# Two-layer trunk: gated recurrence, attention, pooling and feed-forward over 256 tokens

A Trainium2 kernel in Tile, and a series of changes to it. Each change is traced through the code, then its result is given.

The kernel runs two layers over 256 tokens of width 1024, with weights streamed in chunks through `dma_chunk`, split by `split_chunk` into a high and a low float32r part, and multiplied in three passes by `mm3`. The main code issues the projections into four PSUM banks of tag "g", while `hgrn_task`, `attn_task` and `pool_task` are generators that `background` advances, two at a time, at each `step_end`. Their tiles come from shared tags: ten "h" slots, seven "w", four "m" and four PSUM banks of tag "t". The scheduler derives all semaphores from the tile accesses, and `finish` forces the remaining instructions of one kind of task to be issued at a given point in the code. Large activations take single slots such as "s4" to "s8", which later tiles of the layer reuse.

## The inputs

The reference program's inputs, by name, type and shape:

~~~text
x: float32 [1, 256, 1024]
p: float32 [2, 1, 256, 256]
w_in: float32 [2, 1024, 13824]
pool_w: float32 [2, 4, 256, 256]
pool_scale: float32 [2, 1024]
w_branch_a: float32 [2, 1024, 1024]
w_branch_b: float32 [2, 512, 1024]
w_branch_c: float32 [2, 1024, 1024]
hgrn_lb_logits: float32 [2, 2048]
hgrn_norm_w: float32 [2, 1024]
w_out: float32 [2, 1024, 1024]
ln1_g: float32 [2, 1024]
ln1_b: float32 [2, 1024]
w_ffn_gate: float32 [2, 1024, 2816]
w_ffn_up: float32 [2, 1024, 2816]
w_ffn_down: float32 [2, 2816, 1024]
w_ple_proj: float32 [2, 256, 1024]
w_ple_gate: float32 [2, 1024, 1024]
ln2_g: float32 [2, 1024]
ln2_b: float32 [2, 1024]
~~~

## The kernel

This version passes the check below.

~~~python
from contextlib import ExitStack
import concourse.bass as bass
import concourse.tile as tile
from concourse import mybir
from concourse.masks import make_identity
from concourse._compat import with_exitstack
F32 = mybir.dt.float32
F32R = mybir.dt.float32r
I32 = mybir.dt.int32
AF = mybir.ActivationFunctionType
ALU = mybir.AluOpType
AX = mybir.AxisListType
P = 128
D = 1024
S = 256
KD = D // P
DEPTH = 2
ALPHA = (2 * DEPTH) ** 0.25
LN_EPS = 1e-5
RMS_EPS = 1e-6
FFN = 2816
NF = FFN // P
HEADS = 12
DH_SCALE = 128.0 ** -0.5
C_A, C_QA, C_KA, C_VA, C_QH, C_IH, C_FF, C_FB, C_GH, C_GATE = (
    0, 1024, 2560, 4096, 5632, 6656, 7680, 8704, 9728, 10752)
K_DIST = 0
K_MASK = K_DIST + 1024
K_TRIF = K_MASK + 544
K_TRIB = K_TRIF + 64
K_EDGE = K_TRIB + 64
K_END = K_EDGE + 4 * 16
def slope(h):
    return 2.0 ** (-8.0 * (h + 1) / HEADS)
def constants():
    import numpy as np
    c = np.zeros((P, K_END), np.float32)
    tok = np.zeros(S, np.int64)
    for t in range(S):
        tok[(t % 2) * 128 + t // 2] = t
    rat = slope(4) / slope(0)
    dist = np.full((P, 2, 512), 1e30, np.float64)
    for qt in range(2):
        q = tok[qt * P:(qt + 1) * P][:, None]
        k = tok[None, :]
        off = np.abs(q - k)
        dist[:, qt, 0:256] = np.where(off <= 64, off, 1e30)
        k = tok[qt * P:(qt + 1) * P][None, :]
        off = np.abs(q - k)
        dist[:, qt, 256:384] = np.where((off % 4 == 0) & (off <= 256), off * rat, 1e30)
        dist[:, qt, 384:512] = np.where((off % 16 == 0) & (off <= 1024), off * rat * rat, 1e30)
    c[:, K_DIST:K_DIST + 1024] = dist.reshape(P, 1024)
    c[:, K_MASK:K_MASK + 544:32] = 1.0
    row = (np.arange(P) % 64)[:, None]
    col = np.arange(64)[None, :]
    c[:, K_TRIF:K_TRIF + 64] = row <= col
    c[:, K_TRIB:K_TRIB + 64] = row >= col
    for g in range(4):
        w = 2 << g
        h = w // 2
        for t in range(h):
            c[:, K_EDGE + 16 * g + t] = w / (t + h)
        for i, t in enumerate(range(S - h + 1, S)):
            c[:, K_EDGE + 16 * g + 8 + i] = w / (S - t + h)
    return c
@with_exitstack
def trunk(ctx: ExitStack, tc: tile.TileContext, x, p, w_in, pool_w, pool_scale, w_branch_a,
          w_branch_b, w_branch_c, hgrn_lb_logits, hgrn_norm_w, w_out, ln1_g, ln1_b, w_ffn_gate,
          w_ffn_up, w_ffn_down, w_ple_proj, w_ple_gate, ln2_g, ln2_b, consts, out):
    nc = tc.nc
    V, A, PE, G = nc.vector, nc.scalar, nc.tensor, nc.gpsimd
    cst = ctx.enter_context(tc.tile_pool(name="cst", bufs=1))
    sl = ctx.enter_context(tc.tile_pool(name="sl", bufs=1))
    wp = ctx.enter_context(tc.tile_pool(name="wp", bufs=3))
    tp = ctx.enter_context(tc.tile_pool(name="tp", bufs=1))
    sm = ctx.enter_context(tc.tile_pool(name="sm", bufs=4))
    psg = ctx.enter_context(tc.tile_pool(name="psg", bufs=4, space=bass.MemoryType.PSUM))
    pst = ctx.enter_context(tc.tile_pool(name="pst", bufs=4, space=bass.MemoryType.PSUM))
    def slot(tag, shape, dt=F32):
        return sl.tile(shape, dt, tag=tag, name=tag)
    def work(shape, dt=F32):
        return tp.tile(shape, dt, tag="w", bufs=7, name="w")
    def misc(shape, dt=F32):
        return tp.tile(shape, dt, tag="m", bufs=4, name="m")
    def half2k(shape, dt=F32):
        return tp.tile(shape, dt, tag="h", bufs=10, name="h")
    def small(shape, tag):
        return sm.tile(shape, F32, tag=tag, name=tag)
    def gbank():
        return psg.tile([P, 512], F32, tag="g", name="g")
    def tbank():
        return pst.tile([P, 512], F32, tag="t", name="t")
    def f(ap):
        return ap.bitcast(F32)
    ident = cst.tile([P, P], F32, name="ident")
    make_identity(nc, ident)
    xt = slot("x", [P, 2, D])
    def load_x(t):
        for hf in range(2):
            cs = slice(512 * hf, 512 * hf + 512)
            nc.sync.dma_start(out=xt[:, t, cs], in_=x[0, t * P:(t + 1) * P, cs])
    chunks = []
    def cols(w, c0):
        chunks.append((w[:, c0:c0 + 256].rearrange("(k p) c -> p k c", p=P), 8))
    def blk(w, r0, c0):
        chunks.append((w[r0:r0 + 512, c0:c0 + 512].rearrange("(k p) c -> p k c", p=P), 4))
    def rws(w, r0):
        chunks.append((w[r0:r0 + 256, :].rearrange("(k p) c -> p k c", p=P), 2))
    for l in range(DEPTH):
        for c0 in (C_IH, C_IH + 512, C_GH, C_GH + 512):
            blk(w_in[l], 0, c0)
            blk(w_in[l], 512, c0)
        for hp in range(4):
            for c0 in (C_QH, C_FF, C_FB):
                cols(w_in[l], c0 + 256 * hp)
        for c0 in (C_VA, C_VA + 512, C_VA + 1024):
            blk(w_in[l], 0, c0)
            blk(w_in[l], 512, c0)
        for jp in range(2):
            for c0 in (C_QA, C_KA):
                for g in range(3):
                    cols(w_in[l], c0 + 512 * g + 256 * jp)
        for g in range(4):
            cols(w_in[l], C_A + 256 * g)
        for c in range(4):
            cols(w_in[l], C_GATE + 2048 + 256 * c)
            cols(w_branch_c[l], 256 * c)
        chunks.append((pool_w[l].rearrange("g (k p) c -> p (g k) c", p=P), 8))
        for c in range(2):
            blk(w_branch_b[l], 0, 512 * c)
            cols(w_in[l], C_GATE + 1024 + 512 * c)
            cols(w_in[l], C_GATE + 1024 + 512 * c + 256)
        for c in range(4):
            cols(w_in[l], C_GATE + 256 * c)
            cols(w_branch_a[l], 256 * c)
        for c in range(4):
            rws(w_out[l], 256 * c)
        rws(w_ple_proj[l], 0)
        for c in range(2):
            blk(w_ple_gate[l], 0, 512 * c)
            blk(w_ple_gate[l], 512, 512 * c)
        for c in range(NF // 2):
            cols(w_ffn_gate[l], 256 * c)
            cols(w_ffn_up[l], 256 * c)
        for c in range(NF // 2):
            rws(w_ffn_down[l], 256 * c)
    NCH = len(chunks)
    raw, split = {}, {}
    pos = {"dma": 0, "split": 0, "use": 0}
    def pieces(i, k):
        n = {0: 4, 1: 2}.get(i, 1)
        return [slice(j * k // n, (j + 1) * k // n) for j in range(n)]
    def dma_chunk():
        i = pos["dma"]
        if i >= NCH:
            return
        src, k = chunks[i]
        t = wp.tile([P, k, 2048 // k], F32, tag="raw", name="raw")
        for ks in pieces(i, k):
            nc.sync.dma_start(out=t[:, ks, :], in_=src[:, ks, :])
        raw[i] = t
        pos["dma"] += 1
    def split_chunk():
        i = pos["split"]
        if i >= NCH:
            return
        k = chunks[i][1]
        t = raw.pop(i)
        hi = wp.tile([P, k, 2048 // k], F32R, tag="whi", name="whi")
        lo = wp.tile([P, k, 2048 // k], F32R, tag="wlo", name="wlo")
        for ks in pieces(i, k):
            A.activation(out=hi[:, ks, :], in_=t[:, ks, :], func=AF.Copy)
            V.tensor_tensor(out=lo[:, ks, :], in0=t[:, ks, :], in1=f(hi[:, ks, :]), op=ALU.subtract)
        split[i] = (hi, lo)
        pos["split"] += 1
        dma_chunk()
    def use_chunk():
        i = pos["use"]
        pos["use"] += 1
        return split.pop(i)
    tasks = []
    busy = []
    def background(budget=3000, width=2):
        slept = set()
        while budget > 0:
            act = [t for t in tasks[:width] if id(t) not in slept]
            if not act:
                return
            t = act[0]
            try:
                c = next(t[1])
                if c is None:
                    slept.add(id(t))
                else:
                    budget -= c
            except StopIteration:
                tasks.remove(t)
    def finish(kind):
        while any(t[0] == kind for t in tasks):
            background(10 ** 9)
    def step_end():
        split_chunk()
        background()
    def mm3(ps, a, b, first, last):
        (ah, al), (bh, bl) = a, b
        PE.matmul(ps, lhsT=ah, rhs=bh, start=first, stop=False)
        PE.matmul(ps, lhsT=ah, rhs=bl, start=False, stop=False)
        PE.matmul(ps, lhsT=al, rhs=bh, start=False, stop=last)
    def gemm_cols(w, act, ps, nk=8, m0=0, nm=2):
        for m in range(nm):
            for k in range(nk):
                ms = slice((m0 + m) * P, (m0 + m + 1) * P)
                mm3(ps[:, m * S:(m + 1) * S], (w[0][:, k, ms], w[1][:, k, ms]),
                    act(k), k == 0, k == nk - 1)
    def xk(k):
        return xh[:, k, :], xl[:, k, :]
    def xtok(k, t):
        return xh[:, k, t * P:(t + 1) * P], xl[:, k, t * P:(t + 1) * P]
    def xperm(k, t):
        return xh[:, k, t:S:2], xl[:, k, t:S:2]
    def gemm_tok(ws, act, evac):
        for t in range(2):
            ps = gbank()
            for k in range(KD):
                w = ws[k // 4]
                mm3(ps, act(k, t), (w[0][:, k % 4, :], w[1][:, k % 4, :]), k == 0, k == KD - 1)
            evac(t, ps)
    def tok_block(act, evac):
        ws = [use_chunk(), use_chunk()]
        gemm_tok(ws, act, evac)
        step_end()
        step_end()
    def split_to(hi, lo, src, scale=None):
        if scale is None:
            A.activation(out=hi, in_=src, func=AF.Copy)
            V.tensor_tensor(out=lo, in0=src, in1=f(hi), op=ALU.subtract)
        else:
            A.activation(out=hi, in_=src, func=AF.Copy, scale=scale)
            V.scalar_tensor_tensor(out=lo, in0=src, scalar=scale, in1=f(hi), op0=ALU.mult, op1=ALU.subtract)
    def rsqrt(out, v, n):
        y = small([P, n], "rs_y")
        G.tensor_tensor(out=y, in0=v, in1=mhalf.to_broadcast([P, n]) if n > 1 else mhalf, op=ALU.pow)
        t = small([P, n], "rs_t")
        V.tensor_tensor(out=t, in0=y, in1=y, op=ALU.mult)
        V.tensor_tensor(out=t, in0=t, in1=v, op=ALU.mult)
        V.tensor_scalar(out=t, in0=t, scalar1=-0.5, scalar2=1.5, op0=ALU.mult, op1=ALU.add)
        V.tensor_tensor(out=out, in0=t, in1=y, op=ALU.mult)
    def transpose_x(t, hf):
        ps = tbank()
        for k in range(4):
            PE.transpose(ps[:, k * P:(k + 1) * P], xt[:, t, (4 * hf + k) * P:(4 * hf + k + 1) * P], ident)
        v = ps.rearrange("p (k t) -> p k t", t=P)
        split_to(xh[:, 4 * hf:4 * hf + 4, t * P:(t + 1) * P],
                 xl[:, 4 * hf:4 * hf + 4, t * P:(t + 1) * P], v)
    def layer_norm(t, gb, ress, then):
        st = small([P, 2, 6], "ln_st")
        for hf, (base, scale, ps) in enumerate(ress):
            dst = xt[:, t, 512 * hf:512 * hf + 512]
            if scale is None:
                V.tensor_tensor(out=dst, in0=base, in1=ps, op=ALU.add)
            else:
                V.scalar_tensor_tensor(out=dst, in0=base, scalar=scale, in1=ps, op0=ALU.mult, op1=ALU.add)
            V.bn_stats(out=st[:, hf, :], in_=dst)
        mv = small([P, 2], "ln_mv")
        V.bn_aggr(out=mv, in_=st)
        ve = small([P, 1], "ln_ve")
        V.tensor_scalar(out=ve, in0=mv[:, 1:2], scalar1=LN_EPS, scalar2=None, op0=ALU.add)
        r = small([P, 1], "ln_r")
        rsqrt(r, ve, 1)
        for hf in range(2):
            cs = slice(512 * hf, 512 * hf + 512)
            V.scalar_tensor_tensor(out=xt[:, t, cs], in0=xt[:, t, cs], scalar=mv[:, 0:1], in1=gb[:, 0, cs],
                                   op0=ALU.subtract, op1=ALU.mult)
            V.scalar_tensor_tensor(out=xt[:, t, cs], in0=xt[:, t, cs], scalar=r, in1=gb[:, 1, cs],
                                   op0=ALU.mult, op1=ALU.add)
            then(t, hf)
    def load_gb(tag, g, b):
        t = slot(tag, [P, 2, D])
        nc.scalar.dma_start(out=t[:, 0, :], in_=g[None, :].to_broadcast([P, D]))
        nc.scalar.dma_start(out=t[:, 1, :], in_=b[None, :].to_broadcast([P, D]))
        return t
    def hgrn_task(l, hp, q, ff, kf, fb, kb, vt, gt, oh, ol):
        F, B = attF, attB
        while busy:
            yield None
        busy.append(hp)
        dg = None
        smask = kc[:, K_MASK:K_MASK + 512]
        emask = kc[:, K_MASK + 1:K_MASK + 513]
        def c32(a):
            return a.rearrange("p (h b c u) -> p (h b) c u", h=2, c=2, u=32)
        def c4(a):
            return a.rearrange("p (h b c u) -> p h b c u", h=2, c=2, u=32)
        for d in range(2):
            fwd = d == 0
            e, la = (0, 1) if fwd else (1, 0)
            ft, kt = (ff, kf) if fwd else (fb, kb)
            f0 = ft[:, 1:513]
            Ct, Rt, inv = work([P, 512]), work([P, 512]), work([P, 512])
            if fwd:
                V.tensor_tensor_scan(out=Ct, data0=smask, data1=f0, initial=0.0, op0=ALU.max, op1=ALU.mult)
                yield 600
                V.tensor_tensor_scan(out=Rt[:, ::-1], data0=ft[:, 2:514][:, ::-1], data1=emask[:, ::-1],
                                     initial=0.0, op0=ALU.mult, op1=ALU.max)
            else:
                V.tensor_tensor_scan(out=Ct[:, ::-1], data0=emask[:, ::-1], data1=f0[:, ::-1],
                                     initial=0.0, op0=ALU.max, op1=ALU.mult)
                yield 600
                V.tensor_tensor_scan(out=Rt, data0=ft[:, 0:512], data1=smask, initial=0.0,
                                     op0=ALU.mult, op1=ALU.max)
            yield 600
            C, R, I, q3, k3 = c32(Ct), c32(Rt), c32(inv), c32(q), c32(kt)
            V.reciprocal(out=I[:, :, e, :], in_=R[:, :, e, :])
            yield 1670
            V.reciprocal(out=I[:, :, la, :], in_=C[:, :, la, :])
            yield 1670
            QI, KI = work([P, 512]), work([P, 512])
            q2, k2 = c32(QI), c32(KI)
            V.tensor_tensor(out=q2[:, :, e, :], in0=q3[:, :, e, :], in1=I[:, :, e, :], op=ALU.mult)
            V.tensor_tensor(out=q2[:, :, la, :], in0=q3[:, :, la, :], in1=C[:, :, la, :], op=ALU.mult)
            yield 660
            V.tensor_tensor(out=k2[:, :, e, :], in0=k3[:, :, e, :], in1=R[:, :, e, :], op=ALU.mult)
            V.tensor_tensor(out=k2[:, :, la, :], in0=k3[:, :, la, :], in1=I[:, :, la, :], op=ALU.mult)
            yield 660
            u = 31 if fwd else 0
            tot = c4(Ct)[:, :, :, :, u:u + 1]
            QL = work([P, 2, 5, 64])
            KL = work([P, 2, 5, 64])
            qb = range(1, 4) if fwd else range(0, 3)
            kb_ = range(0, 3) if fwd else range(1, 4)
            for L, blks, src, intra, own, far, fac in (
                    (QL, qb, q, QI, e, la, Ct), (KL, kb_, kt, KI, la, e, Rt)):
                for h in range(2):
                    b0 = blks[0]
                    cs = slice(h * S + 64 * b0, h * S + 64 * b0 + 192)
                    dst = L[:, h, 0:5:2, :].rearrange("p b (c u) -> p b c u", u=32)
                    def v(a):
                        return a[:, cs].rearrange("p (b c u) -> p b c u", c=2, u=32)
                    V.tensor_tensor(out=dst[:, :, own, :], in0=v(src)[:, :, own, :],
                                    in1=v(fac)[:, :, own, :], op=ALU.mult)
                    V.tensor_tensor(out=dst[:, :, far, :], in0=v(intra)[:, :, far, :],
                                    in1=tot[:, h, b0:b0 + 3, own, :].to_broadcast([P, 3, 32]), op=ALU.mult)
                    yield 400
            t64 = small([P, 2, 4, 1], "t64")
            V.tensor_tensor(out=t64, in0=tot[:, :, :, 0, :], in1=tot[:, :, :, 1, :], op=ALU.mult)
            for L, lo_side, sc in ((QL, not fwd, 2 if fwd else 1), (KL, fwd, 1 if fwd else 2)):
                s_pos, d_pos = (0, 1) if lo_side else (4, 3)
                V.tensor_tensor(out=L[:, :, d_pos, :], in0=L[:, :, s_pos, :],
                                in1=t64[:, :, sc, :].to_broadcast([P, 2, 64]), op=ALU.mult)
            yield 500
            yield None
            if dg is None:
                dg = tbank()
            for h in range(2):
                for b in range(4):
                    cs = slice(h * S + 64 * b, h * S + 64 * b + 64)
                    po, co = 64 * (b % 2), d * S + (2 * h + b // 2) * 64
                    PE.matmul(dg[po:po + 64, co:co + 64], lhsT=KI[:, cs], rhs=QI[:, cs], start=True, stop=True)
            if d == 0:
                cr, lg = tbank(), tbank()
            for h in range(2):
                for t in range(2):
                    po = 0 if fwd else 64
                    co = (2 * h + t) * 64
                    PE.matmul(cr[po:po + 64, co:co + 64], lhsT=KL[:, h, 4 * t, :], rhs=QL[:, h, 4 * t, :],
                              start=True, stop=True)
                qp = QL[:, h, 2:4, :] if fwd else QL[:, h, 1:3, :]
                kp = KL[:, h, 1:3, :] if fwd else KL[:, h, 2:4, :]
                co = (2 * h + d) * P
                PE.matmul(lg[:, co:co + P], lhsT=kp.rearrange("p b u -> p (b u)"),
                          rhs=qp.rearrange("p b u -> p (b u)"), start=True, stop=True)
            if d == 1:
                busy.clear()
            yield None
        for d, t, k in ((0, F, K_TRIF), (1, B, K_TRIB)):
            V.copy_predicated(out=t, mask=kc[:, k:k + 64].bitcast(I32)[:, None, :].to_broadcast([P, 4, 64]),
                              data=dg[:, d * S:(d + 1) * S].rearrange("p (g c) -> p g c", c=64))
            yield 330
        at = misc([P, 4, P])
        al = misc([P, 4, P])
        for hf in range(2):
            r = slice(64 * hf, 64 * hf + 64)
            A.activation(out=at[r, :, 64 * (1 - hf):64 * (1 - hf) + 64],
                         in_=cr[r, 0:256].rearrange("p (g c) -> p g c", c=64), func=AF.Copy)
            V.tensor_tensor(out=at[r, :, 64 * hf:64 * hf + 64], in0=F[r], in1=B[r], op=ALU.add)
        A.activation(out=al, in_=lg.rearrange("p (g c) -> p g c", c=P), func=AF.Copy)
        yield 660
        yield None
        po = tbank()
        for t in range(2):
            for h in range(2):
                hs = slice((2 * hp + h) * P, (2 * hp + h + 1) * P)
                o = po[:, (2 * t + h) * P:(2 * t + h + 1) * P]
                PE.matmul(o, lhsT=at[:, 2 * h + t, :], rhs=vt[:, t, hs], start=True, stop=False)
                PE.matmul(o, lhsT=al[:, 2 * h + 1 - t, :], rhs=vt[:, 1 - t, hs], start=False, stop=True)
        yield None
        ms = small([P, 4], "ms")
        sq = misc([P, 512])
        for i in range(4):
            A.activation(out=sq[:, i * P:(i + 1) * P], in_=po[:, i * P:(i + 1) * P], func=AF.Square,
                         accum_out=ms[:, i:i + 1])
        V.tensor_scalar(out=ms, in0=ms, scalar1=1.0 / P, scalar2=RMS_EPS, op0=ALU.mult, op1=ALU.add)
        r = small([P, 4], "rms")
        rsqrt(r, ms, 4)
        yield 700
        for t in range(2):
            for h in range(2):
                hs = slice((2 * hp + h) * P, (2 * hp + h + 1) * P)
                i = 2 * t + h
                V.scalar_tensor_tensor(out=gt[:, t, hs], in0=po[:, i * P:(i + 1) * P], scalar=r[:, i:i + 1],
                                       in1=gt[:, t, hs], op0=ALU.mult, op1=ALU.mult)
            yield 400
        yield None
        pt = tbank()
        for h in range(2):
            hs = slice((2 * hp + h) * P, (2 * hp + h + 1) * P)
            for t in range(2):
                PE.transpose(pt[:, h * S + t * P:h * S + (t + 1) * P], gt[:, t, hs], ident)
        yield None
        for h in range(2):
            k = 2 * hp + h
            nw = vec[:, 16 + 8 * l + k:17 + 8 * l + k]
            split_to(oh[:, k, :], ol[:, k, :], pt[:, h * S:(h + 1) * S], nw)
            yield 330
    def attn_task(j, qs, ks, va, vb, ob):
        hh = j % 2
        sj = slope(j)
        po = None
        for t in range(2):
            ts_ = slice(hh * S + t * P, hh * S + (t + 1) * P)
            ps = tbank()
            PE.matmul(ps[:, 0:256], lhsT=qs[0][:, ts_], rhs=ks[0][:, hh * S:(hh + 1) * S], start=True, stop=True)
            PE.matmul(ps[:, 256:384], lhsT=qs[1][:, ts_], rhs=ks[1][:, ts_], start=True, stop=True)
            PE.matmul(ps[:, 384:512], lhsT=qs[2][:, ts_], rhs=ks[2][:, ts_], start=True, stop=True)
            yield None
            sc = misc([P, 512])
            mx = small([P, 1], "mx")
            V.tensor_tensor_reduce(out=sc, in0=ps, in1=kc[:, K_DIST + 512 * t:K_DIST + 512 * t + 512],
                                   scale=sj, scalar=-3.0e38, op0=ALU.subtract, op1=ALU.max, accum_out=mx)
            nm = small([P, 1], "nm")
            V.tensor_scalar(out=nm, in0=mx, scalar1=-1.0, scalar2=None, op0=ALU.mult)
            den = small([P, 1], "den")
            A.activation(out=sc, in_=sc, func=AF.Exp, bias=nm, accum_out=den)
            yield 900
            rd = small([P, 1], "rd")
            V.reciprocal(out=rd, in_=den)
            V.tensor_scalar(out=sc, in0=sc, scalar1=rd, scalar2=None, op0=ALU.mult)
            yield 500
            yield None
            pp = tbank()
            for i in range(4):
                PE.transpose(pp[:, i * P:(i + 1) * P], sc[:, i * P:(i + 1) * P], ident)
            pt = misc([P, 512])
            A.activation(out=pt, in_=pp, func=AF.Copy)
            yield None
            if po is None:
                po = tbank()
            o = po[:, t * P:(t + 1) * P]
            js = slice(j * P, (j + 1) * P)
            PE.matmul(o, lhsT=va[:, 0, js], rhs=pt[:, 0:P], start=True, stop=False)
            PE.matmul(o, lhsT=va[:, 1, js], rhs=pt[:, P:2 * P], start=False, stop=False)
            PE.matmul(o, lhsT=va[:, t, 512 + j * P:512 + (j + 1) * P], rhs=pt[:, 2 * P:3 * P], start=False, stop=False)
            PE.matmul(o, lhsT=vb[:, t, js], rhs=pt[:, 3 * P:4 * P], start=False, stop=True)
        yield None
        src = po[:, 0:S].rearrange("p (r i) -> p r i", r=2)
        def nat(a):
            return a.rearrange("p (i r) -> p r i", r=2)
        split_to(nat(ob[:, 0, j, :]), nat(ob[:, 1, j, :]), src)
        yield 330
    def pool_task(g, a, mix):
        while busy or any(t[0] == "attn1" for t in tasks):
            yield None
        busy.append(g)
        w = 2 << g
        h = w // 2
        cur = a
        lo = 0
        n = 272
        for s in range(g + 1):
            nxt = work([P, 2, 272])
            sh = 1 if s == 0 else 1 << (s - 1)
            l2 = lo + sh
            r2 = n if s == 0 else n - sh
            right = 0 if s == 0 else sh
            V.tensor_tensor(out=nxt[:, :, l2:r2], in0=cur[:, :, l2 - sh:r2 - sh],
                            in1=cur[:, :, l2 + right:r2 + right], op=ALU.add)
            cur, lo, n = nxt, l2, r2
            yield 620
        ed = kc[:, K_EDGE + 16 * g:K_EDGE + 16 * g + 16]
        V.tensor_tensor(out=cur[:, :, 8:8 + h], in0=cur[:, :, 8:8 + h],
                        in1=ed[:, None, 0:h].to_broadcast([P, 2, h]), op=ALU.mult)
        if h > 1:
            V.tensor_tensor(out=cur[:, :, 265 - h:264], in0=cur[:, :, 265 - h:264],
                            in1=ed[:, None, 8:7 + h].to_broadcast([P, 2, h - 1]), op=ALU.mult)
        V.scalar_tensor_tensor(out=a[:, :, 8:264], in0=cur[:, :, 8:264], scalar=1.0 / w, in1=a[:, :, 8:264],
                               op0=ALU.mult, op1=ALU.subtract)
        busy.clear()
        yield 850
        mh, ml = half2k([P, 2, S], F32R), half2k([P, 2, S], F32R)
        split_to(mh, ml, a[:, :, 8:264])
        mix[g] = (mh, ml)
        yield 600
    xh, xl = slot("xh", [P, KD, S], F32R), slot("xl", [P, KD, S], F32R)
    load_x(0)
    dma_chunk()
    load_x(1)
    dma_chunk()
    dma_chunk()
    for hf in range(2):
        transpose_x(0, hf)
    split_chunk()
    split_chunk()
    for hf in range(2):
        transpose_x(1, hf)
    split_chunk()
    kc = cst.tile([P, K_END], F32, name="kc")
    nc.sync.dma_start(out=kc, in_=consts)
    rows = tp.tile([64, P], F32, tag="h", bufs=10, name="rows")
    for i, src in enumerate((pool_scale, hgrn_norm_w)):
        nc.sync.dma_start(out=rows[16 * i:16 * i + 16, :], in_=src.rearrange("l (k p) -> (l k) p", p=P))
    nc.sync.dma_start(out=rows[32:64, :], in_=hgrn_lb_logits.rearrange("l (k p) -> (l k) p", p=P))
    psc = tbank()
    PE.transpose(psc[:, 0:64], rows, ident[0:64, 0:64])
    vec = cst.tile([P, 64], F32, name="vec")
    V.tensor_copy(out=vec, in_=psc[:, 0:64])
    lbm = cst.tile([P, 16], F32, name="lbm")
    lbe = cst.tile([P, 2, 16], F32, name="lbe")
    lbd = cst.tile([P, 16], F32, name="lbd")
    lb = cst.tile([P, 16], F32, name="lb")
    omlb = cst.tile([P, 16], F32, name="omlb")
    mhalf = cst.tile([P, 1], F32, name="mhalf")
    V.memset(mhalf, -0.5)
    V.tensor_tensor(out=lbm, in0=vec[:, 32:48], in1=vec[:, 48:64], op=ALU.max)
    for l in range(2):
        V.tensor_tensor(out=lbe[:, l, :], in0=vec[:, 32 + 16 * l:48 + 16 * l], in1=lbm, op=ALU.subtract)
    A.activation(out=lbe, in_=lbe, func=AF.Exp)
    V.tensor_tensor(out=lbd, in0=lbe[:, 0, :], in1=lbe[:, 1, :], op=ALU.add)
    V.reciprocal(out=lbd, in_=lbd)
    for l in range(2):
        V.tensor_tensor(out=lbe[:, l, :], in0=lbe[:, l, :], in1=lbd, op=ALU.mult)
    V.tensor_tensor(out=lb, in0=lbe[:, 0, :], in1=lbe[:, 1, :], op=ALU.add)
    V.tensor_tensor(out=lb, in0=lb, in1=lbe[:, 0, :], op=ALU.subtract)
    V.tensor_scalar(out=omlb, in0=lb, scalar1=-1.0, scalar2=1.0, op0=ALU.mult, op1=ALU.add)
    attF = cst.tile([P, 4, 64], F32, name="attF")
    attB = cst.tile([P, 4, 64], F32, name="attB")
    G.memset(attF, 0.0)
    G.memset(attB, 0.0)
    for l in range(DEPTH):
        vt = slot("s4", [P, 2, D])
        gt = slot("s5", [P, 2, D])
        for hf in range(2):
            def ev(t, ps):
                A.activation(out=vt[:, t, 512 * hf:512 * hf + 512], in_=ps, func=AF.Copy)
            tok_block(xtok, ev)
        for hf in range(2):
            def ev(t, ps):
                s = misc([P, 512])
                A.activation(out=s, in_=ps, func=AF.Sigmoid)
                V.tensor_tensor(out=gt[:, t, 512 * hf:512 * hf + 512], in0=ps, in1=s, op=ALU.mult)
            tok_block(xtok, ev)
        oh, ol = slot("sa", [P, KD, S], F32R), slot("sb", [P, KD, S], F32R)
        for hp in range(4):
            q = half2k([P, 512])
            ps = gbank()
            gemm_cols(use_chunk(), xk, ps)
            A.activation(out=q, in_=ps, func=AF.Sigmoid)
            V.tensor_tensor(out=q, in0=q, in1=ps, op=ALU.mult)
            step_end()
            fk = []
            for d in range(2):
                ft, kt = half2k([P, 514]), half2k([P, 512])
                ps = gbank()
                gemm_cols(use_chunk(), xk, ps)
                A.activation(out=ft[:, 1:513], in_=ps, func=AF.Sigmoid)
                V.tensor_scalar(out=ft[:, 0:514:513], in0=ft[:, 1:513:511], scalar1=1.0, scalar2=1.0,
                                op0=ALU.max, op1=ALU.min)
                A.activation(out=kt, in_=ps, func=AF.Sigmoid, scale=-1.0)
                if l > 0:
                    for h in range(2):
                        i = 8 * d + 2 * hp + h
                        V.tensor_scalar(out=ft[:, 1 + h * S:1 + (h + 1) * S], in0=ft[:, 1 + h * S:1 + (h + 1) * S],
                                        scalar1=omlb[:, i:i + 1], scalar2=lb[:, i:i + 1], op0=ALU.mult, op1=ALU.add)
                        V.tensor_scalar(out=kt[:, h * S:(h + 1) * S], in0=kt[:, h * S:(h + 1) * S],
                                        scalar1=omlb[:, i:i + 1], scalar2=None, op0=ALU.mult)
                fk += [ft, kt]
                if d == 1:
                    tasks.append(("hgrn", hgrn_task(l, hp, q, *fk, vt, gt, oh, ol)))
                step_end()
        va = slot("s6", [P, 2, D])
        vb = slot("s7", [P, 2, 512])
        for c in range(3):
            def ev(t, ps):
                dst = va[:, t, 512 * c:512 * c + 512] if c < 2 else vb[:, t, :]
                A.activation(out=dst, in_=ps, func=AF.Copy)
            tok_block(xperm, ev)
        ob = slot("s8", [P, 2, 4, S], F32R)
        for jp in range(2):
            qk = []
            for i in range(6):
                ps = gbank()
                gemm_cols(use_chunk(), xk, ps)
                if jp == 1 and i == 4:
                    finish("attn0")
                t = half2k([P, 512])
                for h in range(2):
                    A.activation(out=t[:, h * S:(h + 1) * S].rearrange("p (r i) -> p r i", r=2),
                                 in_=ps[:, h * S:(h + 1) * S].rearrange("p (i r) -> p r i", r=2),
                                 func=AF.Copy, scale=DH_SCALE / slope(2 * jp + h) if i < 3 else 1.0)
                qk.append(t)
                if i == 5:
                    for h in range(2):
                        tasks.append((f"attn{jp}", attn_task(2 * jp + h, qk[0:3], qk[3:6], va, vb, ob)))
                step_end()
        mix = {}
        for g in range(4):
            ps = gbank()
            gemm_cols(use_chunk(), xk, ps)
            a = half2k([P, 2, 272])
            A.activation(out=a[:, :, 8:264], in_=ps.rearrange("p (m t) -> p m t", t=S), func=AF.Copy)
            for c0 in (0, 264):
                V.tensor_scalar(out=a[:, :, c0:c0 + 8], in0=a[:, :, 8:16], scalar1=0.0, scalar2=0.0,
                                op0=ALU.max, op1=ALU.min)
            tasks.append(("pool", pool_task(g, a, mix)))
            step_end()
        finish("hgrn")
        mg = slot("s4", [P, KD, S])
        def gate(ps):
            s = misc([P, 512])
            A.activation(out=s, in_=ps, func=AF.Tanh, scale=0.5)
            return s
        def merge(s, y, c, first):
            dst = mg[:, 2 * c:2 * c + 2, :].rearrange("p m t -> p (m t)")
            if first:
                V.scalar_tensor_tensor(out=dst, in0=s, scalar=1.0, in1=y, op0=ALU.add, op1=ALU.mult)
            else:
                V.scalar_tensor_tensor(out=s, in0=s, scalar=1.0, in1=y, op0=ALU.add, op1=ALU.mult)
                V.tensor_tensor(out=dst, in0=dst, in1=s, op=ALU.add)
        for c in range(4):
            ps = gbank()
            gemm_cols(use_chunk(), xk, ps)
            s = gate(ps)
            step_end()
            ps = gbank()
            gemm_cols(use_chunk(), lambda k: (oh[:, k, :], ol[:, k, :]), ps)
            merge(s, ps, c, True)
            step_end()
        finish("attn1")
        finish("pool")
        ph, pl_ = slot("s6", [P, KD, S], F32R), slot("s5", [P, KD, S], F32R)
        w = use_chunk()
        for g in range(4):
            ps = gbank()
            mh, ml = mix[g]
            for m in range(2):
                for k in range(2):
                    ms = slice(m * P, (m + 1) * P)
                    mm3(ps[:, m * S:(m + 1) * S], (w[0][:, 2 * g + k, ms], w[1][:, 2 * g + k, ms]),
                        (mh[:, k, :], ml[:, k, :]), k == 0, k == 1)
                i = 2 * g + m
                split_to(ph[:, i, :], pl_[:, i, :], ps[:, m * S:(m + 1) * S], vec[:, 8 * l + i:8 * l + i + 1])
        step_end()
        for c in range(2):
            pb = [gbank(), gbank()]
            w = use_chunk()
            for i in range(2):
                gemm_cols(w, lambda k: (ob[:, 0, k, :], ob[:, 1, k, :]), pb[i], nk=4, m0=2 * i)
            step_end()
            for i in range(2):
                ps = gbank()
                gemm_cols(use_chunk(), xk, ps)
                merge(gate(ps), pb[i], 2 * c + i, False)
                step_end()
        mh, ml = None, None
        for c in range(4):
            ps = gbank()
            gemm_cols(use_chunk(), xk, ps)
            s = gate(ps)
            step_end()
            ps = gbank()
            gemm_cols(use_chunk(), lambda k: (ph[:, k, :], pl_[:, k, :]), ps)
            merge(s, ps, c, False)
            if mh is None:
                mh, ml = slot("sa", [P, KD, S], F32R), slot("sb", [P, KD, S], F32R)
            ks = slice(2 * c, 2 * c + 2)
            A.activation(out=mh[:, ks, :], in_=mg[:, ks, :], func=AF.Copy, scale=0.5)
            V.scalar_tensor_tensor(out=ml[:, ks, :], in0=mg[:, ks, :], scalar=0.5, in1=f(mh[:, ks, :]),
                                   op0=ALU.mult, op1=ALU.subtract)
            step_end()
        pT = slot("s7", [P, 2, S])
        nc.scalar.dma_start(out=pT, in_=p[l, 0].rearrange("(t p) c -> p t c", p=P))
        tpp = slot("s8", [P, 2, 2, S], F32R)
        tph, tpl = tpp[:, 0], tpp[:, 1]
        ps = tbank()
        for k in range(2):
            for t in range(2):
                PE.transpose(ps[:, k * S + t * P:k * S + (t + 1) * P], pT[:, t, k * P:(k + 1) * P], ident)
        split_to(tph.rearrange("p k t -> p (k t)"), tpl.rearrange("p k t -> p (k t)"), ps)
        gb = load_gb("s5", ln1_g[l], ln1_b[l])
        def rows_gemm(n, late, act, base):
            banks = [[gbank(), gbank()], [gbank(), gbank()]]
            held = []
            def part(i, w, t, hfs=(0, 1)):
                for hf in hfs:
                    cs = slice(512 * hf, 512 * hf + 512)
                    for k in range(2):
                        mm3(banks[t][hf], act(2 * i + k, t), (w[0][:, k, cs], w[1][:, k, cs]),
                            i == 0 and k == 0, i == n - 1 and k == 1)
            for i in range(n):
                w = use_chunk()
                if i < n - late:
                    part(i, w, 0)
                    part(i, w, 1)
                    step_end()
                else:
                    held.append((i, w))
            for t in range(2):
                for hf in range(2):
                    for i, w in held:
                        part(i, w, t, (hf,))
                base(t, banks[t])
            for _ in held:
                step_end()
        xh, xl = slot("xh", [P, KD, S], F32R), slot("xl", [P, KD, S], F32R)
        def ln1(t, b):
            layer_norm(t, gb, [(xt[:, t, 512 * hf:512 * hf + 512], ALPHA, b[hf]) for hf in range(2)], transpose_x)
        rows_gemm(4, 2, lambda k, t: (mh[:, k, t * P:(t + 1) * P], ml[:, k, t * P:(t + 1) * P]), ln1)
        pl2 = slot("s6", [P, 2, D])
        w = use_chunk()
        for t in range(2):
            for hf in range(2):
                ps = gbank()
                cs = slice(512 * hf, 512 * hf + 512)
                for k in range(2):
                    tk = slice(t * P, (t + 1) * P)
                    mm3(ps, (tph[:, k, tk], tpl[:, k, tk]), (w[0][:, k, cs], w[1][:, k, cs]), k == 0, k == 1)
                A.activation(out=pl2[:, t, cs], in_=ps, func=AF.Copy, scale=0.5)
        step_end()
        for hf in range(2):
            cs = slice(512 * hf, 512 * hf + 512)
            def ev(t, ps):
                s = gate(ps)
                V.scalar_tensor_tensor(out=s, in0=s, scalar=1.0, in1=pl2[:, t, cs], op0=ALU.add, op1=ALU.mult)
                V.scalar_tensor_tensor(out=xt[:, t, cs], in0=xt[:, t, cs], scalar=ALPHA, in1=s,
                                       op0=ALU.mult, op1=ALU.add)
            tok_block(xtok, ev)
        hs = [slot(tag, [P, 2, 4, S], F32R) for tag in ("sa", "sb", "s4", "s5", "s8")]
        hs.append(slot("s7", [P, 2, 2, S], F32R))
        for c in range(NF // 2):
            pg, pu = gbank(), gbank()
            gemm_cols(use_chunk(), xk, pg)
            s = misc([P, 2, S])
            A.activation(out=s, in_=pg.rearrange("p (m t) -> p m t", t=S), func=AF.Silu)
            step_end()
            gemm_cols(use_chunk(), xk, pu)
            V.tensor_tensor(out=s, in0=s, in1=pu.rearrange("p (m t) -> p m t", t=S), op=ALU.mult)
            i = 2 * (c % 2)
            split_to(hs[c // 2][:, 0, i:i + 2, :], hs[c // 2][:, 1, i:i + 2, :], s)
            step_end()
        gb = load_gb("s6", ln2_g[l], ln2_b[l])
        xh, xl = slot("xh", [P, KD, S], F32R), slot("xl", [P, KD, S], F32R)
        last = l == DEPTH - 1
        def store(t, hf):
            cs = slice(512 * hf, 512 * hf + 512)
            nc.sync.dma_start(out=out[0, t * P:(t + 1) * P, cs], in_=xt[:, t, cs])
        def ln2(t, b):
            layer_norm(t, gb, [(xt[:, t, 512 * hf:512 * hf + 512], None, b[hf]) for hf in range(2)],
                       store if last else transpose_x)
        def hact(k, t):
            a = hs[k // 4]
            tk = slice(t * P, (t + 1) * P)
            return a[:, 0, k % 4, tk], a[:, 1, k % 4, tk]
        rows_gemm(NF // 2, 3, hact, ln2)
_INS = ['x', 'p', 'w_in', 'pool_w', 'pool_scale', 'w_branch_a', 'w_branch_b', 'w_branch_c',
        'hgrn_lb_logits', 'hgrn_norm_w', 'w_out', 'ln1_g', 'ln1_b', 'w_ffn_gate', 'w_ffn_up',
        'w_ffn_down', 'w_ple_proj', 'w_ple_gate', 'ln2_g', 'ln2_b']
_OUTS = [((1, S, D), 'float32')]
def kernel(**inputs):
    import numpy as _np
    import concourse.bacc as _bacc
    import concourse.tile as _tile
    from concourse import mybir as _mybir
    from concourse.bass_utils import run_bass_kernel_spmd as _run
    nc = _bacc.Bacc("TRN2", target_bir_lowering=False, num_devices=1)
    arrays, args = {}, []
    given = {name: inputs[name] for name in _INS}
    given["consts"] = constants()
    for name, a in given.items():
        a = _np.ascontiguousarray(a)
        arrays[f"in_{name}_dram"] = a
        args.append(nc.dram_tensor(f"in_{name}_dram", a.shape, _mybir.dt.from_np(a.dtype), kind="ExternalInput").ap())
    for i, (shape, dtype) in enumerate(_OUTS):
        dt = _mybir.dt.from_np(_np.dtype(dtype))
        args.append(nc.dram_tensor(f"out_{i}_dram", shape, dt, kind="ExternalOutput").ap())
    with _tile.TileContext(nc) as tc:
        trunk(tc, *args)
    r = _run(nc, [arrays], core_ids=[0])
    got = tuple(r.results[0][f"out_{i}_dram"] for i in range(len(_OUTS)))
    return got[0]
~~~

## The check

Each version is built for the chip and then run in the instruction-level simulator with its race detector on. The run must end, and the outputs must be finite and agree with the reference within bounds. A version can fail by a data race (a PSUM bank conflict among them), a semaphore race, a deadlock, NaN or inf, wrong values, a read of memory that it has not written, or a refusal by the build. The simulator fills memory that was never written with NaN and refuses most reads of bytes that still belong to an earlier tile. Tile gives a tile its slot at its first write; tiles of one tag take their slots in the order in which the code first writes them, while other ready work may be reordered; a deadlock over slots is found when the kernel is built.

## Change 1, to the kernel above

This one passes the check and is taken as given; some later changes start from it.

~~~diff
--- before.py
+++ after.py
@@ -514,11 +514,11 @@
         transpose_x(1, hf)
     split_chunk()
     kc = cst.tile([P, K_END], F32, name="kc")
-    nc.sync.dma_start(out=kc, in_=consts)
+    nc.gpsimd.dma_start(out=kc, in_=consts)
     rows = tp.tile([64, P], F32, tag="h", bufs=10, name="rows")
     for i, src in enumerate((pool_scale, hgrn_norm_w)):
-        nc.sync.dma_start(out=rows[16 * i:16 * i + 16, :], in_=src.rearrange("l (k p) -> (l k) p", p=P))
-    nc.sync.dma_start(out=rows[32:64, :], in_=hgrn_lb_logits.rearrange("l (k p) -> (l k) p", p=P))
+        nc.gpsimd.dma_start(out=rows[16 * i:16 * i + 16, :], in_=src.rearrange("l (k p) -> (l k) p", p=P))
+    nc.gpsimd.dma_start(out=rows[32:64, :], in_=hgrn_lb_logits.rearrange("l (k p) -> (l k) p", p=P))
     psc = tbank()
     PE.transpose(psc[:, 0:64], rows, ident[0:64, 0:64])
     vec = cst.tile([P, 64], F32, name="vec")
~~~

## Change 2, on top of change 1

This one passes the check and is taken as given; some later changes start from it.

~~~diff
--- before.py
+++ after.py
@@ -468,7 +468,7 @@
         split_to(nat(ob[:, 0, j, :]), nat(ob[:, 1, j, :]), src)
         yield 330
     def pool_task(g, a, mix):
-        while busy or any(t[0] == "attn1" for t in tasks):
+        while busy:
             yield None
         busy.append(g)
         w = 2 << g
~~~

## Change 3, on top of change 2

~~~diff
--- before.py
+++ after.py
@@ -569,11 +569,10 @@
             fk = []
             for d in range(2):
                 ft, kt = half2k([P, 514]), half2k([P, 512])
+                V.memset(ft[:, 0:514:513], 1.0)
                 ps = gbank()
                 gemm_cols(use_chunk(), xk, ps)
                 A.activation(out=ft[:, 1:513], in_=ps, func=AF.Sigmoid)
-                V.tensor_scalar(out=ft[:, 0:514:513], in0=ft[:, 1:513:511], scalar1=1.0, scalar2=1.0,
-                                op0=ALU.max, op1=ALU.min)
                 A.activation(out=kt, in_=ps, func=AF.Sigmoid, scale=-1.0)
                 if l > 0:
                     for h in range(2):
@@ -599,8 +598,6 @@
             for i in range(6):
                 ps = gbank()
                 gemm_cols(use_chunk(), xk, ps)
-                if jp == 1 and i == 4:
-                    finish("attn0")
                 t = half2k([P, 512])
                 for h in range(2):
                     A.activation(out=t[:, h * S:(h + 1) * S].rearrange("p (r i) -> p r i", r=2),
@@ -609,17 +606,16 @@
                 qk.append(t)
                 if i == 5:
                     for h in range(2):
-                        tasks.append((f"attn{jp}", attn_task(2 * jp + h, qk[0:3], qk[3:6], va, vb, ob)))
+                        tasks.append(("attn", attn_task(2 * jp + h, qk[0:3], qk[3:6], va, vb, ob)))
                 step_end()
         mix = {}
         for g in range(4):
             ps = gbank()
             gemm_cols(use_chunk(), xk, ps)
             a = half2k([P, 2, 272])
+            V.memset(a[:, :, 0:8], 0.0)
+            V.memset(a[:, :, 264:272], 0.0)
             A.activation(out=a[:, :, 8:264], in_=ps.rearrange("p (m t) -> p m t", t=S), func=AF.Copy)
-            for c0 in (0, 264):
-                V.tensor_scalar(out=a[:, :, c0:c0 + 8], in0=a[:, :, 8:16], scalar1=0.0, scalar2=0.0,
-                                op0=ALU.max, op1=ALU.min)
             tasks.append(("pool", pool_task(g, a, mix)))
             step_end()
         finish("hgrn")
@@ -644,7 +640,7 @@
             gemm_cols(use_chunk(), lambda k: (oh[:, k, :], ol[:, k, :]), ps)
             merge(s, ps, c, True)
             step_end()
-        finish("attn1")
+        finish("attn")
         finish("pool")
         ph, pl_ = slot("s6", [P, KD, S], F32R), slot("s5", [P, KD, S], F32R)
         w = use_chunk()
@@ -686,10 +682,9 @@
             V.scalar_tensor_tensor(out=ml[:, ks, :], in0=mg[:, ks, :], scalar=0.5, in1=f(mh[:, ks, :]),
                                    op0=ALU.mult, op1=ALU.subtract)
             step_end()
-        pT = slot("s7", [P, 2, S])
+        pT = half2k([P, 2, S])
         nc.scalar.dma_start(out=pT, in_=p[l, 0].rearrange("(t p) c -> p t c", p=P))
-        tpp = slot("s8", [P, 2, 2, S], F32R)
-        tph, tpl = tpp[:, 0], tpp[:, 1]
+        tph, tpl = half2k([P, 2, S], F32R), half2k([P, 2, S], F32R)
         ps = tbank()
         for k in range(2):
             for t in range(2):
~~~

The change presets the edges of `ft` and `a` by memset, drops `finish("attn0")`, names all attention tasks "attn", and moves `pT`, `tph` and `tpl` to `half2k`. Two things are to be checked: whether every tag "h" tile can get its slot from readers that do not wait on it, and whether the memsets cover every edge column that the scans and `pool_task` read.

Tag "h" has ten slots, filled by six `qk` tiles of `jp == 0` and four of `jp == 1`; the fifth needs one of the first six. Tasks j = 0 and j = 1 both read all six, up to their `t = 1` scores. `background` runs two tasks, and the fourth `hgrn_task`, with two passes of 7960 units and eight sleeps, leaves only in `finish("hgrn")`. There j = 1 gets its first turn and issues its `t = 0` scores alone.

Its `sc` must follow the first `s` of `gate` in tag "m", and that `s` needs a "g" bank. All four are held by the fifth and sixth `qk` and by g = 0 and g = 1, which empty only into "h" tiles from the waiting one on. So `s`, `sc`, the `pp` that reads `sc`, and the `t = 1` scores never come, and no "h" slot is freed.

The memsets do cover columns 0 and 513 of `ft`, and 0 to 7 and 264 to 271 of `a`.

Verdict: it deadlocks.

Result: the version deadlocked.

~~~text
DeadlockException: Deadlock detected!
Tile h_2428 (needed by I-2429, InstActivation from kernel.py::603) is waiting for a slot of tag 'h' (without tag= or offset=, a tile's tag is its name) of pool 'tp' (bufs=10); all of that tag's slots are held by h_1650, h_1727, h_1821, h_1891, h_1967, h_2031, h_2110, h_2187, h_2264, h_2358.
Tile g_2681 (needed by I-2682, InstMatmult from kernel.py::206) is waiting for a slot of tag 'g' (without tag= or offset=, a tile's tag is its name) of pool 'psg' (bufs=4); all of that tag's slots are held by g_2379, g_2455, g_2523, g_2606.
Tile whi_2734 (needed by I-2736, InstActivation from kernel.py::172) is waiting for a slot of tag 'whi' (without tag= or offset=, a tile's tag is its name) of pool 'wp' (bufs=3); all of that tag's slots are held by whi_2507, whi_2576, whi_2659.
[cut]
~~~

## Change 4, on top of change 1

~~~diff
--- before.py
+++ after.py
@@ -572,8 +572,6 @@
                 ps = gbank()
                 gemm_cols(use_chunk(), xk, ps)
                 A.activation(out=ft[:, 1:513], in_=ps, func=AF.Sigmoid)
-                V.tensor_scalar(out=ft[:, 0:514:513], in0=ft[:, 1:513:511], scalar1=1.0, scalar2=1.0,
-                                op0=ALU.max, op1=ALU.min)
                 A.activation(out=kt, in_=ps, func=AF.Sigmoid, scale=-1.0)
                 if l > 0:
                     for h in range(2):
@@ -599,8 +597,6 @@
             for i in range(6):
                 ps = gbank()
                 gemm_cols(use_chunk(), xk, ps)
-                if jp == 1 and i == 4:
-                    finish("attn0")
                 t = half2k([P, 512])
                 for h in range(2):
                     A.activation(out=t[:, h * S:(h + 1) * S].rearrange("p (r i) -> p r i", r=2),
~~~

The change removes the `V.tensor_scalar` that writes columns 0 and 513 of `ft`, and the `finish("attn0")` call before the fifth `qk` tile of the second pair. Two things are to be checked: whether each column of `ft` that the `Rt` scans read has been written in that tile, and whether the later `qk` tiles can get tag "h" slots from `attn_task` readers still queued.

`A.activation(out=ft[:, 1:513], ...)` writes columns 1 to 512 of `ft`, and the scaling for `l > 0` stays inside them. The forward `Rt` scan reads `ft[:, 2:514]` and the backward one `ft[:, 0:512]`, so columns 513 and 0 are read with no writer. That fault belongs to the run; the slots fail first, when the kernel is built.

Tag "h" has ten slots, filled by six `qk` tiles of `jp == 0` and four of `jp == 1`; the fifth waits. Tasks j = 0 and j = 1 read all six up to their `t = 1` scores. `background` runs two tasks, and the fourth `hgrn_task` leaves only in `finish("hgrn")`, where j = 1 first runs and issues its `t = 0` scores alone.

Its `sc` must follow the first `s` of `gate` in tag "m", and that `s` needs a "g" bank. The fifth and sixth `qk` and g = 0 and g = 1 hold all four, and empty only into "h" tiles from the waiting one on. So `s`, `sc`, `pp` and the `t = 1` scores never come.

Verdict: it deadlocks.

Result: the version deadlocked.

~~~text
DeadlockException: Deadlock detected!
Tile s7_4409 (needed by I-4410, InstDMACopy from kernel.py::686) is waiting for a slot of tag 's7' (without tag= or offset=, a tile's tag is its name) of pool 'sl' (bufs=1); all of that tag's slots are held by s7_1287.
Tile h_2420 (needed by I-2421, InstActivation from kernel.py::602) is waiting for a slot of tag 'h' (without tag= or offset=, a tile's tag is its name) of pool 'tp' (bufs=10); all of that tag's slots are held by h_1642, h_1719, h_1813, h_1883, h_1959, h_2023, h_2102, h_2179, h_2256, h_2350.
Tile g_2673 (needed by I-2674, InstMatmult from kernel.py::206) is waiting for a slot of tag 'g' (without tag= or offset=, a tile's tag is its name) of pool 'psg' (bufs=4); all of that tag's slots are held by g_2371, g_2447, g_2515, g_2598.
[cut]
~~~

## Change 5, on top of change 2

~~~diff
--- before.py
+++ after.py
@@ -599,8 +599,6 @@
             for i in range(6):
                 ps = gbank()
                 gemm_cols(use_chunk(), xk, ps)
-                if jp == 1 and i == 4:
-                    finish("attn0")
                 t = half2k([P, 512])
                 for h in range(2):
                     A.activation(out=t[:, h * S:(h + 1) * S].rearrange("p (r i) -> p r i", r=2),
@@ -609,7 +607,7 @@
                 qk.append(t)
                 if i == 5:
                     for h in range(2):
-                        tasks.append((f"attn{jp}", attn_task(2 * jp + h, qk[0:3], qk[3:6], va, vb, ob)))
+                        tasks.append(("attn", attn_task(2 * jp + h, qk[0:3], qk[3:6], va, vb, ob)))
                 step_end()
         mix = {}
         for g in range(4):
@@ -644,7 +642,7 @@
             gemm_cols(use_chunk(), lambda k: (oh[:, k, :], ol[:, k, :]), ps)
             merge(s, ps, c, True)
             step_end()
-        finish("attn1")
+        finish("attn")
         finish("pool")
         ph, pl_ = slot("s6", [P, KD, S], F32R), slot("s5", [P, KD, S], F32R)
         w = use_chunk()
~~~

The change removes `finish("attn0")` from the `qk` loop, names every attention task "attn", and drains them with `finish("attn")`. Two things are to be checked: whether the tag "h" slots for the last `qk` tiles of `jp == 1` are freed by reads that do not depend on those tiles, and whether every `attn_task` has been issued before `ph` takes the "s6" slot of `va`.

The `qk` loop writes twelve tiles of tag "h", which has ten slots. Six of `jp == 0` and four of `jp == 1` fill them, so the fifth of `jp == 1` needs a slot of the first six. Those are read by tasks j = 0 and j = 1, up to the `t = 1` scores of each. Once the third `hgrn_task` has left the list, `tasks[:width]` holds the fourth and j = 0. The fourth leaves in `finish("hgrn")`, after the pool loop; there j = 1 issues its `t = 0` scores and sleeps.

The next tile of tag "m" is the `s` of `gate`, and j = 1's `sc` comes behind it in that tag. `s` reads a "g" bank, but the fifth and sixth `qk` and g = 0 and g = 1 hold all four until they are copied into "h" tiles, the first being the waiting one. Without `sc` there is no `pp`, without `pp` no `t = 1` scores, and no slot is freed.

`finish("attn")` does issue every attention task before `ph`; the circle closes earlier.

Verdict: it deadlocks.

Result: the version deadlocked.

~~~text
DeadlockException: Deadlock detected!
Tile s7_4417 (needed by I-4418, InstDMACopy from kernel.py::688) is waiting for a slot of tag 's7' (without tag= or offset=, a tile's tag is its name) of pool 'sl' (bufs=1); all of that tag's slots are held by s7_1295.
Tile h_2428 (needed by I-2429, InstActivation from kernel.py::604) is waiting for a slot of tag 'h' (without tag= or offset=, a tile's tag is its name) of pool 'tp' (bufs=10); all of that tag's slots are held by h_1650, h_1727, h_1821, h_1891, h_1967, h_2031, h_2110, h_2187, h_2264, h_2358.
Tile g_2681 (needed by I-2682, InstMatmult from kernel.py::206) is waiting for a slot of tag 'g' (without tag= or offset=, a tile's tag is its name) of pool 'psg' (bufs=4); all of that tag's slots are held by g_2379, g_2455, g_2523, g_2606.
[cut]
~~~

## Change 6, on top of change 2

~~~diff
--- before.py
+++ after.py
@@ -599,8 +599,6 @@
             for i in range(6):
                 ps = gbank()
                 gemm_cols(use_chunk(), xk, ps)
-                if jp == 1 and i == 4:
-                    finish("attn0")
                 t = half2k([P, 512])
                 for h in range(2):
                     A.activation(out=t[:, h * S:(h + 1) * S].rearrange("p (r i) -> p r i", r=2),
@@ -609,7 +607,7 @@
                 qk.append(t)
                 if i == 5:
                     for h in range(2):
-                        tasks.append((f"attn{jp}", attn_task(2 * jp + h, qk[0:3], qk[3:6], va, vb, ob)))
+                        tasks.append(("attn", attn_task(2 * jp + h, qk[0:3], qk[3:6], va, vb, ob)))
                 step_end()
         mix = {}
         for g in range(4):
@@ -644,7 +642,7 @@
             gemm_cols(use_chunk(), lambda k: (oh[:, k, :], ol[:, k, :]), ps)
             merge(s, ps, c, True)
             step_end()
-        finish("attn1")
+        finish("attn")
         finish("pool")
         ph, pl_ = slot("s6", [P, KD, S], F32R), slot("s5", [P, KD, S], F32R)
         w = use_chunk()
@@ -686,10 +684,9 @@
             V.scalar_tensor_tensor(out=ml[:, ks, :], in0=mg[:, ks, :], scalar=0.5, in1=f(mh[:, ks, :]),
                                    op0=ALU.mult, op1=ALU.subtract)
             step_end()
-        pT = slot("s7", [P, 2, S])
+        pT = half2k([P, 2, S])
         nc.scalar.dma_start(out=pT, in_=p[l, 0].rearrange("(t p) c -> p t c", p=P))
-        tpp = slot("s8", [P, 2, 2, S], F32R)
-        tph, tpl = tpp[:, 0], tpp[:, 1]
+        tph, tpl = half2k([P, 2, S], F32R), half2k([P, 2, S], F32R)
         ps = tbank()
         for k in range(2):
             for t in range(2):
~~~

The change drops `finish("attn0")`, names all attention tasks "attn" with one `finish("attn")`, and takes `pT`, `tph` and `tpl` from `half2k` instead of "s7" and "s8". Two things are to be checked: whether `qk` tiles of `jp == 1` get tag "h" slots without a circular wait on `attn_task`, and whether `tph` and `tpl` keep their slots until the `pl2` matmuls have read them.

Ten slots serve tag "h". After six `qk` tiles of `jp == 0` and four of `jp == 1` they are full, and the fifth tile of `jp == 1` needs one of the first six. Tasks j = 0 and j = 1 read those six, each up to its `t = 1` scores. `background` serves two tasks; the fourth `hgrn_task` and j = 0 occupy both places until `finish("hgrn")`, where j = 1 issues its `t = 0` scores and no more.

Then `gate` codes its first `s` in tag "m", ahead of j = 1's `sc`. That `s` reads a "g" bank. The four banks belong to the fifth and sixth `qk` and to g = 0 and g = 1, and each is released by an activation into an "h" tile, beginning with the waiting one. So `s` is not written, nor `sc`, nor the `pp` that reads it, and the `t = 1` scores behind `pp` never free a slot.

`tph` and `tpl` would keep their slots until the `pl2` matmuls, their last readers, but they come later in the code.

Verdict: it deadlocks.

Result: the version deadlocked.

~~~text
DeadlockException: Deadlock detected!
Tile h_2428 (needed by I-2429, InstActivation from kernel.py::604) is waiting for a slot of tag 'h' (without tag= or offset=, a tile's tag is its name) of pool 'tp' (bufs=10); all of that tag's slots are held by h_1650, h_1727, h_1821, h_1891, h_1967, h_2031, h_2110, h_2187, h_2264, h_2358.
Tile g_2681 (needed by I-2682, InstMatmult from kernel.py::206) is waiting for a slot of tag 'g' (without tag= or offset=, a tile's tag is its name) of pool 'psg' (bufs=4); all of that tag's slots are held by g_2379, g_2455, g_2523, g_2606.
Tile whi_2734 (needed by I-2736, InstActivation from kernel.py::172) is waiting for a slot of tag 'whi' (without tag= or offset=, a tile's tag is its name) of pool 'wp' (bufs=3); all of that tag's slots are held by whi_2507, whi_2576, whi_2659.
[cut]
~~~
